# A change to a kernel

A Trainium2 kernel in raw Bass. Each change is traced through the code before it is run; then its result is given, and at the end why.

## The inputs

From the reference program:

~~~python
D_MODEL = 2048
BATCH = 1
SEQ = 256
DEPTH = 1
D_MIX = D_MODEL
C_CONV = D_MIX // 2
HEAD_DIM = 64
N_HEADS = (D_MIX - C_CONV) // HEAD_DIM
N_KV = 2
GROUP = N_HEADS // N_KV
ATTN_W = N_HEADS * HEAD_DIM
KV_W = N_KV * HEAD_DIM
CONV_WIDTH = 31
WINDOW = 128
BLOCK = 128
LN_EPS = 1e-5
NEG_INF = -1e30
DEEPNORM_ALPHA = (2 * DEPTH) ** 0.25
DEEPNORM_BETA = (8 * DEPTH) ** -0.25
SPLIT_SIZES = (C_CONV, C_CONV, C_CONV, ATTN_W, KV_W, KV_W, ATTN_W)
D_IN = sum(SPLIT_SIZES)
SPLIT_POINTS = tuple(int(p) for p in np.cumsum(SPLIT_SIZES)[:-1])
MEM_LEN = 256
EPS = 1e-6
NEG = -1e30
BIG = 1e30
NSA_HEADS = 8
NSA_KV_HEADS = 2
NSA_GROUP = NSA_HEADS // NSA_KV_HEADS
NSA_DK = 128
NSA_DV = 128
CMP_LEN = 32
CMP_STRIDE = 16
CMP_HIDDEN = 256
SEL_BLOCK = 64
SEL_TOP = 16
WINDOW_2 = 512
NSA_QBLOCK = 64
GLA_HEADS = 4
GLA_DK = 128
GLA_DV = 256
GLA_GATE_RANK = 16
GLA_GATE_NORM = 16.0
GLA_CHUNK = 64
D_MIX_2 = NSA_HEADS * NSA_DV + GLA_HEADS * GLA_DV
MEM_HEADS = 4
MEM_DH = 128
def setup_inputs(seed=0):
    out = dict(first_inputs(seed))
    for name, value in second_inputs(seed + 1).items():
        if name != "x":
            out[name + "_2"] = value
    return out
def setup_inputs(seed=0):
    import zlib
    import numpy as np
    out = dict(_drawn_inputs(seed))
    spreads = {}
    factors = {'b_in': 7.48,
     'conv_b': 6.968,
     'conv_ln_g': 2.712,
     'conv_ln_b': 8.0,
     'sinks': 8.0,
     'g_q_2': 2.92,
     'g_kc_2': 7.798,
     'g_ks_2': 5.559,
     'g_kw_2': 5.297,
     'b_gk_2': 3.714,
     'g_gla_out_2': 3.132,
     'g_cross_2': 8.0,
     'g_mem_2': 8.0,
     'g_cq_2': 8.0,
     'g_ck_2': 8.0,
     'g_ffn_2': 8.0}
    for name, (base, spread) in spreads.items():
        noise = np.random.default_rng([zlib.crc32(name.encode()), seed]).standard_normal(out[name].shape)
        drawn = base * np.exp(spread * noise) if base else spread * noise
        out[name] = jnp.asarray(drawn.astype(out[name].dtype))
    for name, factor in factors.items():
        out[name] = (out[name] * factor).astype(out[name].dtype)
    return out
~~~

## The kernel

This version passes the check below. Parts that the changes do not touch are left out, as marked.

~~~python
from contextlib import ExitStack
import concourse.bass as bass
from concourse import mybir
P = 128
ALU = mybir.AluOpType
ACT = mybir.ActivationFunctionType
F32 = mybir.dt.float32
F32R = mybir.dt.float32r
I32 = mybir.dt.int32
U8 = mybir.dt.uint8
AX_X = mybir.AxisListType.X
T = 256
TT = T // P
D = 2048
KT = D // P
NG = 512
# ... lines 17 to 31 left out
DK = 128
# ... lines 33 to 36 left out
MH = 4
# ... lines 38 to 43 left out
def stack_kernel(nc, a, out):
    w_in, w_out, w_in2, w_out2 = a["w_in"][0], a["w_out"][0], a["w_in_2"][0], a["w_out_2"][0]
    groups = []
    def group(name, w, col, n, kt=KT, k0=0, x0=0, opens=True, closes=True):
# ... lines 48 to 55 left out
    for name, col, n in (("cm0", 0, 512), ("cm1", T, 512),
                         ("q0", 3 * C, 512), ("q1", 3 * C + 512, 512), ("kv", 4 * C, 256),
                         ("cm2", 2 * T, 512), ("cm3", 3 * T, 512),
                         ("ag0", 4 * C + 256, 512), ("ag1", 4 * C + 768, 512),
                         ("ga0", 2 * C, 512), ("ga1", 2 * C + 512, 512)):
# ... lines 61 to 63 left out
    for name, col, n in (("ncmp", 1024, 512), ("nq0", 0, 512), ("nq1", 512, 512), ("nslc", 1536, 512),
                         ("nwin", 2048, 512), ("glq0", 2560, 280), ("lq1", 2840, 256),
                         ("lar0", 4632, 272), ("lk", 3096, 512), ("lv0", 3608, 512), ("lv1", 4120, 512),
                         ("lr1", 4904, 512), ("lr2", 5416, 256)):
# ... lines 68 to 81 left out
    G = {g["name"]: g for g in groups}
# ... lines 83 to 117 left out
    with ExitStack() as ctx:
        def sem(name):
            return ctx.enter_context(nc.semaphore(name))
# ... lines 121 to 123 left out
        ctx.enter_context(nc.sbuf_tensor("fence", [P, (nc.sbuf_usable_end - BASE) // 4 - 16], F32))
# ... lines 125 to 131 left out
        aH = put("aH", 80, [P, KT, T], F32R)
        aL = put("aL", 96, [P, KT, T], F32R)
# ... lines 134 to 142 left out
        ident = const("ident", [P, P])
        ones = const("ones", [P, T])
        NCOL = 101
        cols = const("cols", [P, 197])
# ... lines 147 to 159 left out
        mv = const("mv", [P, TT, 2])
        assert small[0] <= nc.sbuf_usable_end - BASE, (small[0], nc.sbuf_usable_end - BASE)
        ps_g = [[ctx.enter_context(nc.psum_tensor(f"ps_g{p}{t}", [P, NG], F32)) for t in range(TT)]
                for p in range(2)]
        ps_m = [ctx.enter_context(nc.psum_tensor(f"ps_m{i}", [P, NG], F32)) for i in range(4)]
# ... lines 165 to 172 left out
        s_used = sem("steps_multiplied")
        s_direct = sem("direct_chunks_multiplied")
        s_free = [sem(f"pair{p}_evacuated") for p in range(2)]
# ... lines 176 to 196 left out
            return buf[:, s % NSLOT, :STEP * n]
        def raw_view(s):
            c, n = chunk_of_step[s], step_cols[s]
            half = (s - chunks[c]["step"]) * STEP * n
            return raw[:, c % NRAW, half:half + STEP * n]
        def pair_of(g):
            return g["pair"]
        def evacuated(e, g, later=None):
# ... lines 205 to 210 stand in the diff
            builds[name] = (unit_at, n)
            unit_at += n
        for j in range(FF // NG):
            builds[f"gu{j}"] = (unit_at, 2)
            unit_at += 2
        UNITS_GU = NG // P // 2
        def build_bank(name, u):
            return ps_m[u if name.startswith("gu") else (builds[name][0] + u) % 4]
        def build_pe(pe, name, src, before=None, only=None, later=None):
            u0, n = builds[name]
            turn = UNITS_GU if name.startswith("gu") else 4
            for u in (range(n) if only is None else only):
                if u0 + u >= turn:
                    pe.wait_ge(s_xl, u0 + u - turn + 1 + plus(later, UNITS_GU))
                    if before is not None:
                        before(u)
                elif before is not None:
                    before(u)
                for k in range(2):
                    for t in range(TT):
                        last = pe.transpose(build_bank(name, u)[:, (2 * k + t) * P:(2 * k + t + 1) * P],
                                            src(2 * u + k, t), ident[:])
                last.then_inc(s_xt, 1)
        def build_act(act, name, dst, gain=None, before=None, only=None, later=None, offset=None):
            u0, n = builds[name]
            for u in (range(n) if only is None else only):
                act.wait_ge(s_xt, u0 + u + 1 + plus(later, UNITS_GU))
                if before is not None:
                    before(u)
                bank = build_bank(name, u)
                if gain is None:
                    act.copy(dst(2 * u, 2).rearrange("p k t -> p (k t)"), bank[:]).then_inc(s_xh, 1)
                else:
                    for k in range(2):
                        dst_k, src_k = dst(2 * u + k, 1).rearrange("p k t -> p (k t)"), bank[:, k * T:(k + 1) * T]
                        if offset is None:
                            last = act.activation(dst_k, src_k, ACT.Copy, scale=gain(2 * u + k))
                        else:
                            last = act.activation(dst_k, src_k, ACT.Identity, scale=gain(2 * u + k),
                                                  bias=offset(2 * u + k))
                    last.then_inc(s_xh, 1)
        def build_dve(dve, name, dst_hi, dst_lo, gain=None, only=None, later=None):
            u0, n = builds[name]
            for u in (range(n) if only is None else only):
                dve.wait_ge(s_xh, u0 + u + 1 + plus(later, UNITS_GU))
                bank = build_bank(name, u)
                if gain is None:
                    dve.tensor_tensor(dst_lo(2 * u, 2).rearrange("p k t -> p (k t)"), bank[:],
                                      dst_hi(2 * u, 2).rearrange("p k t -> p (k t)").bitcast(F32),
                                      ALU.subtract).then_inc(s_xl, 1)
                else:
                    for k in range(2):
                        last = dve.scalar_tensor_tensor(
                            out=dst_lo(2 * u + k, 1).rearrange("p k t -> p (k t)"), in0=bank[:, k * T:(k + 1) * T],
                            scalar=gain(2 * u + k), in1=dst_hi(2 * u + k, 1).rearrange("p k t -> p (k t)").bitcast(F32),
                            op0=ALU.mult, op1=ALU.subtract)
                    last.then_inc(s_xl, 1)
        def built(name, k_tiles_done):
            return builds[name][0] + k_tiles_done // 2
        def A(buf, k0=0):
            return lambda k, n: buf[:, k0 + k:k0 + k + n, :]
# ... lines 272 to 277 left out
        def gemm(pe, g, j, opH, opL, before=None, later=None, used=1):
            s = g["s0"] + j
            if j == 0 and g["opens"] and g["turn"] >= 1:
                pe.wait_ge(s_free[pair_of(g)], TT * g["turn"] + plus(later, TT))
# ... lines 282 to 299 left out
            if used:
                last.then_inc(s_used, used)
        def gemm_half(pe, g, j, opH, opL, t):
            s = g["s0"] + j
            pe.wait_ge(s_hi, s + 1)
            pe.wait_ge(s_lo, s + 1)
            n = g["n"]
            for k in range(STEP):
                wh = step_view(hi, s)[:, k * n:(k + 1) * n]
                wl = step_view(lo, s)[:, k * n:(k + 1) * n]
                kk = STEP * j + k
                dst = ps_g[pair_of(g)][t][:, :n]
                xh = opH(kk, 1)[:, 0, t * P:(t + 1) * P]
                xl = opL(kk, 1)[:, 0, t * P:(t + 1) * P]
                pe.matmul(dst, xh, wh, start=False, stop=False)
                pe.matmul(dst, xh, wl, start=False, stop=False)
                last = pe.matmul(dst, xl, wh, start=False, stop=(kk == g["kt"] - 1))
            return last
        def gemm_T(pe, g, j, before=None):
            s = g["s0"] + j
            if j == 0 and g["turn"] >= 1:
                pe.wait_ge(s_free[pair_of(g)], TT * g["turn"])
# ... lines 322 to 340 left out
            last.then_inc(s_used, 1)
        def split_hi(act, s, later=None):
            if s >= n_steps:
                return
            if s == 0:
                for k, done in ((0, s_first_hi), (1, s_hi)):
                    act.wait_ge(s_first[k], 32)
                    act.copy(step_view(hi, s)[:, k * NG:(k + 1) * NG], raw_view(s)[:, k * NG:(k + 1) * NG]).then_inc(done, 1)
                return
            wait_raw(act, chunk_of_step[s], later)
            if s >= NSLOT:
                act.wait_ge(s_used, s - NSLOT + 1 + plus_steps(later))
            act.copy(step_view(hi, s), raw_view(s)).then_inc(s_hi, 1)
        def split_lo(dve, s, later=None):
# ... lines 355 to 364 left out
            if s >= NSLOT:
                dve.wait_ge(s_used, s - NSLOT + 1 + plus_steps(later))
# ... lines 367 to 399 left out
        CB, CLG, CLB, GM, GC, GME, GF, BGK, GQ, GKC, GKS, GKW, GCQ, GCK = (
# ... lines 401 to 498 left out
        mH = put("mH", 144, [P, KT, T], F32R)
        mL = put("mL", 181.75, [P, KT, T], F32R)
# ... lines 501 to 503 left out
        keys = put("keys", 132, [P, TT, MH * DK])
        sq_m = put("sq_m", 128, [P, D])
        ckn = put("ckn", 112, [P, TT, MH, DK])
        cvn = put("cvn", 201.75, [P, TT, MH * DK])
        cqn = put("cqn", 197.75, [P, TT, MH, DK])
        scr4 = put("scr4", 116, [P, TT, MH, DK])
        ocn = put("ocn", 116, [P, TT, MH, DK])
        ckT = put("ckT", 120, [P, MH, T])
        cqT = put("cqT", 124, [P, MH, T])
        sS3 = put("sS3", 128, [P, MH, TT, T])
        pT3 = put("pT3", 136, [P, MH, TT, TT, P])
        ocH = put("ocH", 144, [P, 4, T], F32R)
        ocL = put("ocL", 148, [P, 4, T], F32R)
# ... lines 517 to 520 left out
        st3 = stat[:, 40:64]
        ss_m, ss_x2, ss_x3, colcq = st3[:, 0:2], st3[:, 2:4], st3[:, 4:6], st3[:, 6:7]
        ss_ck, ss_cq = st3[:, 8:16], st3[:, 16:24]
        mx3, den3 = st2[:, 0:8].rearrange("p (u t) -> p u t", t=2), st2[:, 8:16].rearrange("p (u t) -> p u t", t=2)
        s_ckr = sem("cross_keys_ready")
        s_sc3 = sem("cross_scores")
        s_sm3 = sem("cross_maxima")
        s_exp3 = sem("cross_exp")
        s_pt3 = sem("cross_probs_transposed")
# ... lines 530 to 535 stand in the diff
        s_gsq = sem("gla_row_squares_summed")
        sq_f = put("sq_f", 136, [P, D])
        s_var = sem("variances")
        s_sqrt = sem("square_roots")
        s_p2 = sem("layer_two_small_weights_landed")
        s_t2 = sem("bank0_written")
        s_t2c = sem("bank0_copied")
        s_t2s = sem("bank0_source_ready")
        s_kp = sem("compress_operands")
# ... lines 545 to 578 left out
        kept_keys = nc.dram_tensor("kept_keys", (P, TT, MH * DK), F32, kind="Internal").ap()
# ... lines 580 to 663 left out
        def _(pool):
# ... lines 665 to 727 left out
            pool.dma_start(mH[:], kept_hi).then_inc(s_back, 16)
            pool.dma_start(mL[:], kept_lo).then_inc(s_back, 16)
# ... lines 730 to 742 left out
        def _(pe):
            pe.wait_ge(s_pool, 2)
            def x_T(us):
                build_pe(pe, "x", lambda k, t: x[:, t, k * P:(k + 1) * P],
                         lambda u: pe.wait_ge(s_x[u // 2], 16), only=us)
            x_T([0, 1])
            def param_columns():
# ... lines 750 to 752 left out
                pe.transpose(ps_m[2][:, NCOL:197], pe_rows[:, :], ident[0:96, 0:96]).then_inc(s_cols, 1)
# ... lines 754 to 834 left out
            for g in groups[:11]:
                for j in range(g["ns"]):
# ... lines 837 to 848 left out
                    if p - 1 in GATE:
                        h = GATE.index(p - 1)
                        build_pe(pe, "yattn", lambda k, t: q_sb[:, t, k * P:(k + 1) * P], before_y,
                                 only=range(2 * h, 2 * h + 2))
# ... lines 853 to 869 left out
            for g in groups[11:17]:
                for j in range(g["ns"]):
                    gemm(pe, g, j, y_operand(yaH, aH[:, 8:]), y_operand(yaL, aL[:, 8:]), before_wo(g))
                    u = g["s0"] + j - G["wo2"]["s0"] - 4
                    if 0 <= u < 8:
                        build_pe(pe, "mem", lambda k, t: memn[:, t, k * P:(k + 1) * P],
                                 lambda u: pe.wait_ge(s_mem, 16), only=[u])
            def h_T(us):
                build_pe(pe, "h", lambda k, t: x[:, t, k * P:(k + 1) * P],
                         lambda u: pe.wait_ge(s_xn, u + 1 if u < 2 else u // 2 + 2), only=us)
            for j in range(G["mk"]["ns"]):
                gemm(pe, G["mk"], j, A(keysH), keys_lo, lambda j: pe.wait_ge(s_xl, built("mem", 2 * j + 2)))
# ... lines 882 to 1062 left out
            for g in groups[18:31]:
                for j in range(g["ns"]):
# ... lines 1065 to 1125 left out
                    if g["name"] == "lr2" and j in y2_units:
                        build_pe(pe, "y2", y2_src, before_y2, only=y2_units[j])
            def hq_T(u):
                evacuated(pe, G[f"w2o{u // 2}"])
                build_pe(pe, "hq", lambda k, t: x[:, t, k * P:(k + 1) * P], only=[u])
            def cross_T(buf, h, rows=None):
# ... lines 1132 to 1134 left out
                else:
                    evacuated(pe, G[rows])
                for i, (hh, t) in enumerate([(hh, t) for hh in (h, h + 1) for t in range(TT)]):
                    last = pe.transpose(ps_m[0][:, i * P:(i + 1) * P], buf[:, t, hh, :], ident[:])
                unit_end(last)
            hq_at = {("w2o2", 1): 0, ("w2o2", 2): 1, ("w2o2", 6): 2, ("w2o2", 7): 3}
            for g in groups[31:37]:
                for j in range(g["ns"]):
                    gemm(pe, g, j, y_operand(y2H, aH[:, 8:]), y_operand(y2L, aL[:, 8:]),
                         (lambda j: pe.wait_ge(s_xl, built("y2", g["x0"] + 2 * j + 2)))
                         if g["name"] in ("w2o0first", "w2o0") else None)
                    if (g["name"], j) in gla_units:
                        build_pe(pe, "y2", y2_src, before_y2, only=gla_units[g["name"], j])
                    if (g["name"], j) in hq_at:
                        hq_T(hq_at[g["name"], j])
                    if (g["name"], j) == ("w2o3", 5):
                        pe.wait_ge(s_xl, built("hq", 8))
                        cross_T(ckn, 0)
                    if (g["name"], j) == ("w2o3", 6):
                        cross_T(ckn, 2)
# ... lines 1155 to 1193 stand in the diff
                    if g["name"] == "mq" and j < 4:
                        hq_T(4 + j)
                    if here == ("mq", 7):
# ... lines 1197 to 1222 stand in the diff
                build_pe(pe, f"gu{j}", lambda k, t: hn[:, t, k * P:(k + 1) * P], before, later=later)
            def gate_up(i, hidden=None, later=None):
                for g in (G[f"fg{i}"], G[f"fu{i}"]):
                    for j in range(g["ns"]):
                        gemm(pe, g, j, A(aH), A(aL),
                             (lambda j: pe.wait_ge(s_xl, built("hf", 2 * j + 2))) if g["name"] == "fg0" else None,
                             later)
                        if g["name"] == "fg0" and j < 4:
                            hf_T([j + 4])
                        if hidden is not None and g["name"] == f"fg{i}" and j == 2:
                            hidden_T(hidden, later)
            for part, (g0, n) in enumerate(PARTS):
# ... lines 1235 to 1237 left out
                for i in range(4):
                    g = G[f"fd{part}{i}"]
                    for j in range(g["ns"] - (NSLOT if g["name"] == "fd13" else 0)):
                        gemm(pe, g, j, A(guH), A(guL),
# ... lines 1242 to 1244 left out
            for t in range(TT):
                for j in range(g["ns"] - NSLOT, g["ns"]):
                    last = gemm_half(pe, g, j, A(guH), A(guL), t)
                    if t == 1:
                        last.then_inc(s_used, 1)
# ... lines 1250 to 1252 left out
        def _(act):
            for s in range(2):
                build_act(act, "x", A(aH), only=[s])
                split_hi(act, s)
            def silu_gate(j):
                evacuated(act, G[f"ag{j}"])
                act.activation(stg[:], stg[:], ACT.Silu).then_inc(s_stga, 1)
            def conv_gate(j):
                g = G[f"cm{j}"]
                psum_ready(act, g)
                act.wait_ge(s_colsb, 1)
                if j >= 2:
                    evacuated(act, G[f"cm{j - 2}"])
                for c in range(2):
                    last = act.activation(stg[:, j % 2, c * T:(c + 1) * T], ps_g[pair_of(g)][1][:, c * T:(c + 1) * T],
                                          ACT.Sigmoid, bias=cols[:, BCG + 2 * j + c:BCG + 2 * j + c + 1])
                last.then_inc(s_stga, 1)
            def columns(name, dst, func, b):
                g = G[name]
                psum_ready(act, g)
                for ct in range(4):
                    last = act.activation(dst(ct), ps_g[pair_of(g)][ct // 2][:, (ct % 2) * T:(ct % 2 + 1) * T], func,
                                          bias=cols[:, b + ct:b + ct + 1])
                    if ct % 2:
                        last.then_inc(s_free[pair_of(g)], 1)
            def k_T():
                act.wait_ge(s_qt, 1)
                act.copy(kT[:].rearrange("p k t -> p (k t)"), ps_m[2][:]).then_inc(s_qT, 1)
            def exps(u):
                act.wait_ge(s_sm, u + 1)
                for h in range(2):
                    n, row = 2 * u + h, sS[:, 2 * (u % 2) + h, :]
                    act.activation(row[:, 0:P], row[:, 0:P], ACT.Exp, bias=mx[:, n, 0:1], accum_out=den[:, n, 0:1])
                    act.activation(row[:, P:], row[:, P:], ACT.Exp, bias=mx[:, n, 1:2], accum_out=den[:, n, 1:2])
                    last = act.activation(esk[:, n, :], mx[:, n, :], ACT.Exp, bias=sinks[:, n:n + 1])
                last.then_inc(s_exp, 1)
            def probs_copy(u, h):
# ... lines 1290 to 1293 left out
                act.copy(pT[:, h, :], ps_m[2][:, 0:3 * P]).then_inc(s_pTc, 1)
# ... lines 1295 to 1300 left out
            def part_copy(i):
                act.wait_ge(s_lns, 2 * i + 1)
                act.copy(ln_part[:], ps_m[1][:, 0:T]).then_inc(s_lnp, 1)
# ... lines 1304 to 1309 left out
            def conv_hi(q):
                act.wait_ge(s_lng, q + 1)
                act.copy(aH[:, 8 + 2 * q:10 + 2 * q, :], cT[:, 2 * q:2 * q + 2, :]).then_inc(s_ych, 1)
            def col(c):
                return cols[:, c:c + 1]
# ... lines 1315 to 1318 left out
            for g in groups[:17]:
                for j in range(g["ns"]):
# ... lines 1321 to 1359 left out
                    if p == LN + 6:
                        act.wait_ge(s_used, first_wo)
# ... lines 1362 to 1409 left out
            def hid_copy(i):
                act.wait_ge(s_direct, 4 * (i + 1))
                act.copy(hid[:, i * T:(i + 1) * T], ps_m[3 - i][:, 0:T]).then_inc(s_hid, 1)
            def cmp_exp():
                act.wait_ge(s_csm, 2)
                act.activation(pc[:, :, :, 0:NCMP].rearrange("p t h n -> p (t h) n"),
                               pc[:, :, :, 0:NCMP].rearrange("p t h n -> p (t h) n"), ACT.Exp).then_inc(s_cexp, 1)
# ... lines 1417 to 1422 left out
            def probs2_copy(u):
# ... lines 1424 to 1426 left out
                act.copy(pT2[:, u % 2, :], ps_m[3][:, 0:3 * P]).then_inc(s_pTc2, 1)
# ... lines 1428 to 1432 left out
            def level_exp(i):
                act.wait_ge(s_gE, i)
                act.activation(E[i % 2][:], E[i % 2][:], ACT.Exp, scale=1.0 / 16.0).then_inc(s_gX, 1)
# ... lines 1436 to 1441 left out
            def log_sigmoid(part):
# ... lines 1443 to 1445 left out
                elif part == 1:
                    act.wait_ge(s_z, 1)
                    act.activation(QK[1][:], QK[1][:], ACT.Exp, scale=-1.0).then_inc(s_z, 1)
# ... lines 1449 to 1472 left out
            def take_keys():
                g = G["mk"]
                psum_ready(act, g)
                for t in range(TT):
                    act.copy(keys[:, t, :], ps_g[pair_of(g)][t][:]).then_inc(s_free[pair_of(g)], 1)
            for g in groups[18:31]:
                for j in range(g["ns"]):
# ... lines 1480 to 1549 left out
                    if here in (("lk", 3), ("lk", 4)):
                        i = j - 3
                        act.wait_ge(s_t2, t2[0] + 1)
                        for h in (2 * i, 2 * i + 1):
                            last = act.activation(gz[:, h * T:(h + 1) * T], ps_m[0][:, (h % 2) * T:(h % 2 + 1) * T],
                                                  ACT.Identity, bias=col(BGK + h))
# ... lines 1556 to 1581 left out
            def hq_hi(u):
                build_act(act, "hq", A(aH), lambda k: col(GC + k), only=[u])
            hq_at = {("w2o2", 2): 0, ("w2o2", 3): 1, ("w2o2", 7): 2, ("w2o3", 0): 3,
                     ("mq", 1): 4, ("mq", 2): 5, ("mq", 3): 6, ("mq", 4): 7}
            for g in groups[31:37]:
                for j in range(g["ns"]):
                    split_hi(act, g["s0"] + j + LEAD)
                    if (g["name"], j) == ("w2o0first", 0):
                        evacuated(act, G["lr1"])
                        evacuated(act, G["lar0"])
                        act.activation(rl[:, :, 0:768], rl[:, :, 0:768], ACT.Silu)
                    if (g["name"], j) == ("w2o0first", 1):
                        evacuated(act, G["lr2"])
# ... lines 1595 to 1599 left out
                        hq_hi(hq_at[here])
                    if here == ("w2o2", 4):
                        root(ss_m)
                    if here == ("w2o3", 2):
                        root(ss_ck)
                    if here == ("w2o3", 6):
                        heads2(ckT, 0, col(GCK))
                    if here == ("w2o3", 7):
                        heads2(ckT, 2, col(GCK))
# ... lines 1609 to 1621 stand in the diff
                    here = (g["name"], j)
                    if here in hq_at:
                        hq_hi(hq_at[here])
                    if here in (("mq", 2), ("mq", 5)):
                        evacuated(act, G["w2o2"])
                        evacuated(act, G["w2o3"])
                        squares(x, ss_x2, sq_m[:], 2, [j // 4])
                    if here == ("mq", 7):
                        root(ss_x2)
                    if here in (("mv", 1), ("mv", 2)):
# ... lines 1632 to 1650 stand in the diff
                    if i == 0 and j < 4:
                        build_act(act, "hf", A(aH), lambda k: col(GF + k), only=[j + 4])
                    if i == 0 and j == 5:
                        squares(x, ss_x3, sq_f[:], 4)
                    if i == 0 and j == 7:
                        root(ss_x3)
                    if j == 3 and hidden is not None:
                        build_act(act, f"gu{hidden}", A_at(guH, at), later=later)
                for j in range(8):
                    split_hi(act, G[f"fu{i}"]["s0"] + j + LEAD, later)
                    if j == 0:
                        g = G[f"fg{i}"]
                        psum_ready(act, g, later)
                        act.wait_ge(s_ffs, 1)
                        if i >= 1:
                            evacuated(act, G[f"fu{i - 1}"], later)
                        for t in range(TT):
                            act.activation(sg[:, t, :], ps_g[pair_of(g)][t][:], ACT.Silu, scale=ss_x3[:, t:t + 1]
                                           ).then_inc(s_free[pair_of(g)], 1)
            for part, (g0, n) in enumerate(PARTS):
# ... lines 1671 to 1676 left out
                for j in range(turn):
                    split_hi(act, first + j)
                    if j == 1:
                        build_act(act, f"gu{g0 + n - 1}", A(guH, 4 * (n - 1)))
# ... lines 1681 to 1687 left out
        def _(dve):
            def link(ins):
                n_dve[0] += 1
                ins.then_inc(s_dve, 1)
                dve.wait_ge(s_dve, n_dve[0])
            split_to = [0]
            def keep_up(p):
                for q in range(split_to[0], p + LEAD + 1):
                    split_lo(dve, q)
                    split_to[0] = q + 1
            for u in range(8):
                build_dve(dve, "x", A(aH), A(aL), only=[u])
# ... lines 1700 to 1702 left out
            dve.tensor_copy(cols[:], ps_m[2][:, 0:197]).then_inc(s_colsb, 1)
# ... lines 1704 to 1706 left out
            def gla_masks():
                dve.wait_ge(s_pool, POOL_CONSTS)
                link(dve.tensor_tensor(iot[:, 0, :], iot[:, 0, :], iot[:, 1, :], ALU.bitwise_xor))
                link(dve.tensor_copy(xorf[:], iot[:, 0, :]))
                link(dve.tensor_tensor(xorf[:], xorf[:], tri[:], ALU.mult))
# ... lines 1712 to 1719 left out
            def evac_gate(j):
# ... lines 1721 to 1723 left out
                for t in range(TT):
                    dve.tensor_tensor(stg[:, t, :], ps_g[pair_of(g)][t][:], b, ALU.add).then_inc(s_free[pair_of(g)], 1)
            def conv_input(j):
# ... lines 1727 to 1729 left out
                for c in range(2):
                    ct = 2 * j + c
                    dve.scalar_tensor_tensor(out=hT[:, ct, TAPS - 1:], in0=ps_g[pair_of(g)][0][:, c * T:(c + 1) * T],
                                             scalar=cols[:, BCV + ct:BCV + ct + 1],
                                             in1=stg[:, j % 2, c * T:(c + 1) * T], op0=ALU.add, op1=ALU.mult
                                             ).then_inc(s_free[pair_of(g)], 1)
# ... lines 1736 to 1804 left out
            def conv_lo(q):
                dve.wait_ge(s_ych, q + 1)
                dve.tensor_tensor(aL[:, 8 + 2 * q:10 + 2 * q, :], cT[:, 2 * q:2 * q + 2, :],
                                  aH[:, 8 + 2 * q:10 + 2 * q, :].bitcast(F32), ALU.subtract).then_inc(s_ycl, 1)
# ... lines 1809 to 1819 left out
            def kv_evac():
# ... lines 1821 to 1823 left out
                for t in range(TT):
# ... lines 1825 to 1828 left out
                    dve.tensor_tensor(v_sb[:, t, :], src[:, P:2 * P], b[:, P:2 * P], ALU.add
                                      ).then_inc(s_free[pair_of(g)], 1)
# ... lines 1831 to 1877 left out
            for j in range(4):
# ... lines 1879 to 1896 left out
                for t in range(TT):
                    dve.tensor_tensor(x[:, t, c], x[:, t, c], ps_g[pair_of(g)][t][:], ALU.add
                                      ).then_inc(s_free[pair_of(g)], 1)
# ... lines 1900 to 1906 left out
            dve.tensor_copy(mean_ln, mv[:, :, 0]).then_inc(s_var, 1)
# ... lines 1908 to 1955 left out
            def evac_rows(name, dst, a0=0, a1=None):
                g = G[name]
                psum_ready(dve, g)
                for t in range(TT):
                    take(g, t, dst(t), a0, a1 or g["n"]).then_inc(s_free[pair_of(g)], 1)
# ... lines 1961 to 1976 left out
            def kv_rows(i, name, v_):
                g = G[name]
                psum_ready(dve, g)
                for t in range(TT):
                    take(g, t, stg2[:, t, 0:T], 0, T)
                    take(g, t, v_[:, t, :], T, 2 * T).then_inc(s_free[pair_of(g)], 1)
# ... lines 1983 to 2059 left out
            for t in range(TT):
# ... lines 2061 to 2063 left out
                last.then_inc(s_free[pair_of(g)], 1)
            evacuated(dve, g)
            def softmax2(u):
# ... lines 2067 to 2073 left out
                dve.tensor_reduce(mx2[:, u, 1:2], sS2[:, u % 2, P:], AX_X, ALU.max, negate=True).then_inc(s_sm2, 1)
# ... lines 2075 to 2098 left out
            for i in range(4, 31):
# ... lines 2100 to 2114 left out
                if i == 16:
# ... lines 2116 to 2118 left out
                    for t in range(TT):
                        take(g, t, stg2[:, t, 0:16], 0, 16)
                        take(g, t, rl[:, t, 0:T], 16, 16 + T).then_inc(s_free[pair_of(g)], 1)
# ... lines 2122 to 2193 left out
            for t in range(TT):
                take(g, t, rl[:, t, T:T + NG], 0, NG).then_inc(s_free[pair_of(g)], 1)
# ... lines 2196 to 2225 left out
            def residual(name, later=None):
                g = G[name]
                j = int(name[-1])
                psum_ready(dve, g, later)
                for t in range(TT):
                    c = x[:, t, bass.ds(j * NG + plus(later, 2 * NG), NG)]
                    dve.tensor_tensor(c, c, ps_g[pair_of(g)][t][:], ALU.add).then_inc(s_free[pair_of(g)], 1)
            def hq_lo(u):
                build_dve(dve, "hq", A(aH), A(aL), lambda k: cols[:, GC + k:GC + k + 1], only=[u])
            def cross_rows(name, scale, dst):
                g = G[name]
                psum_ready(dve, g)
                for t in range(TT):
                    dve.tensor_scalar(dst[:, t].rearrange("p h d -> p (h d)"), ps_g[pair_of(g)][t][:], scale[:, t:t + 1],
                                      None, ALU.mult).then_inc(s_free[pair_of(g)], 1)
                evacuated(dve, g)
# ... lines 2242 to 2248 left out
            variance(ss_m, D)
# ... lines 2250 to 2252 left out
            rooted(ss_m)
            dve.wait_ge(s_back, 16)
            for t in range(TT):
                last = dve.tensor_scalar(ckn[:, t], ckn[:, t], ss_m[:, t:t + 1], None, ALU.mult)
            link(last)
# ... lines 2258 to 2266 left out
            dve.tensor_tensor(ckn[:], ckn[:], ss_ck.rearrange("p (t h) -> p t h", t=TT).unsqueeze(3).to_broadcast(
                [P, TT, MH, DK]), ALU.mult).then_inc(s_ckr, 1)
# ... lines 2269 to 2276 left out
            link(dve.tensor_scalar(colcq, cols[:, GCQ:GCQ + 1], float(DK) ** -0.5, None, ALU.mult))
            keep_up(G["mq"]["s0"] + 7)
            rooted(ss_x2)
            keep_up(G["mv"]["s0"] - 1)
            cross_rows("mq", ss_x2, cqn)
            keep_up(G["mv"]["s0"] + 1)
            head_squares(cqn[:], scr4[:], ss_cq.rearrange("p (t h) -> p t h", t=TT))
            variance(ss_cq, DK)
# ... lines 2285 to 2316 stand in the diff
                roots[0] += 1
                dve.wait_ge(s_sqrt, roots[0])
                dve.reciprocal(ss_x3, ss_x3).then_inc(s_ffs, 1)
                dve.wait_ge(s_ffs, 1)
            def gate_up(i, hidden=None, at=None, later=None):
                for j in range(8):
                    split_lo(dve, G[f"fg{i}"]["s0"] + j + LEAD, later)
                    if i == 0 and j < 4:
                        hf_lo([j + 4])
                    if i == 0 and j == 7:
                        ffn_scale()
                    if j == 3 and hidden is not None:
                        build_dve(dve, f"gu{hidden}", A_at(guH, at), A_at(guL, at), later=later)
# ... lines 2330 to 2332 left out
                evacuated(dve, G[f"fg{i}"], later)
                psum_ready(dve, g, later)
                if hidden is not None:
                    dve.wait_ge(s_xt, built(f"gu{hidden}", 4) + plus(later, UNITS_GU))
                elif i >= 1:
                    dve.wait_ge(s_xt, built(f"gu{i - 1}", 4))
                for t in range(TT):
                    dve.scalar_tensor_tensor(out=hn[:, t, :], in0=ps_g[pair_of(g)][t][:], scalar=ss_x3[:, t:t + 1],
                                             in1=sg[:, t, :], op0=ALU.mult, op1=ALU.mult
                                             ).then_inc(s_free[pair_of(g)], 1)
            for part, (g0, n) in enumerate(PARTS):
# ... lines 2344 to 2348 left out
                build_dve(dve, f"gu{g0 + n - 1}", A(guH, 4 * (n - 1)), A(guL, 4 * (n - 1)))
# ... lines 2350 to 2354 left out
            for t in range(TT):
                if t == 0:
                    dve.wait_ge(s_last, 1)
                else:
                    psum_ready(dve, g)
                for h in range(2):
                    c = slice(3 * NG + h * T, 3 * NG + (h + 1) * T)
                    dve.tensor_tensor(x[:, t, c], x[:, t, c], ps_g[pair_of(g)][t][:, h * T:(h + 1) * T], ALU.add
# ... lines 2363 to 2383 left out
~~~

## The check

Each version is built for the chip and then run in the instruction-level simulator with its race detector on. The run must end, and the outputs must be finite and agree with the reference within bounds. A version can fail by a data race, a semaphore race, a deadlock, NaN or inf, wrong values, a read of memory that it has not written, or a refusal by the build. The simulator fills memory that was never written with NaN and refuses most reads of bytes that still belong to an earlier tile.

## Change 1, to the kernel above

~~~diff
--- before.py
+++ after.py
@@ -205,6 +205,8 @@
             e.wait_ge(s_free[pair_of(g)], TT * (g["turn"] + 1) + plus(later, TT))
         def psum_ready(e, g, later=None):
             e.wait_ge(s_used, g["s0"] + g["ns"] + plus_steps(later))
+        def head_bank(u):
+            return ps_m[(builds["oc"][0] + u) % 4]
         builds = {}
         unit_at = 0
         for name, n in (("x", 8), ("yattn", 4), ("mem", 8), ("h", 8), ("y2", 16 // 2), ("hq", 8), ("oc", 2), ("hf", 8)):
@@ -530,6 +532,8 @@
         s_pTc3 = sem("cross_probs_T_ready")
         s_pv3 = sem("cross_pv")
         s_on = sem("cross_normalized")
+        s_mvh = sem("memory_values_first_half")
+        s_cvh = sem("memory_values_of_heads_2_3")
         s_sqs = sem("squares_scratch")
         s_ffs = sem("ffn_scale_ready")
         s_nsq = sem("nsa_row_squares_summed")
@@ -1155,39 +1159,43 @@
             def scores3(u):
                 if u == 0:
                     pe.wait_ge(s_t2c, t2[0])
-                if u >= 2:
-                    pe.wait_ge(s_exp3, u - 1)
                 for t in range(TT):
-                    last = pe.matmul(ps_m[2 * (u % 2)][:, t * T:(t + 1) * T], cqT[:, u, t * P:(t + 1) * P], ckT[:, u, :],
+                    last = pe.matmul(head_bank(u)[:, t * T:(t + 1) * T], cqT[:, u, t * P:(t + 1) * P], ckT[:, u, :],
                                      start=True, stop=True)
                 last.then_inc(s_sc3, 1)
             def probs3_T(u):
                 pe.wait_ge(s_exp3, u + 1)
-                if u >= 1:
-                    pe.wait_ge(s_pTc3, u)
                 for t in range(TT):
                     for m in range(TT):
                         i = t * TT + m
-                        last = pe.transpose(ps_m[3][:, i * P:(i + 1) * P], sS3[:, u, t, m * P:(m + 1) * P], ident[:])
+                        last = pe.transpose(head_bank(u)[:, i * P:(i + 1) * P], sS3[:, u, t, m * P:(m + 1) * P], ident[:])
                 last.then_inc(s_pt3, 1)
             def pv3(u):
                 pe.wait_ge(s_pTc3, u + 1)
-                if u >= 2:
-                    pe.wait_ge(s_on, u - 1)
-                elif u == 0:
+                if u == 0:
                     evacuated(pe, G["mv"])
+                if u == 2:
+                    pe.wait_ge(s_cvh, 1)
                 for t in range(TT):
                     for m in range(TT):
-                        last = pe.matmul(ps_m[1 + u % 2][:, t * P:(t + 1) * P], pT3[:, u, t, m, :],
+                        last = pe.matmul(head_bank(u)[:, t * P:(t + 1) * P], pT3[:, u, t, m, :],
                                          cvn[:, m, u * DK:(u + 1) * DK], start=(m == 0), stop=(m == TT - 1))
                 last.then_inc(s_pv3, 1)
             for g in groups[37:39]:
                 for j in range(g["ns"]):
                     if g["name"] == "mq":
                         gemm(pe, g, j, A(aH), A(aL), lambda j: pe.wait_ge(s_xl, built("hq", 2 * j + 2)))
-                    else:
+                    elif j < 6:
                         pe.wait_ge(s_back, 48)
                         gemm(pe, g, j, A(mH), A(mL))
+                    elif j == 6:
+                        for t in range(TT):
+                            for jj in (6, 7):
+                                last = gemm_half(pe, g, jj, A(mH), A(mL), t)
+                                if t == 1:
+                                    last.then_inc(s_used, 1)
+                            if t == 0:
+                                last.then_inc(s_mvh, 1)
                     here = (g["name"], j)
                     if here == ("mq", 0):
                         pe.wait_ge(s_t2c, t2[0])
@@ -1197,26 +1205,31 @@
                         pe.wait_ge(s_xl, built("hq", KT))
                     if here in (("mv", 0), ("mv", 1)):
                         cross_T(cqn, 2 * j, "mq")
-                    if here in (("mv", 2), ("mv", 4)):
-                        scores3(j - 2)
-                        scores3(j - 1)
-                    if g["name"] == "mv" and 4 <= j:
-                        probs3_T(j - 4)
-            for u in range(MH):
-                pv3(u)
+                    if here == ("mv", 2):
+                        for u in range(MH):
+                            scores3(u)
+                    if here in (("mv", 4), ("mv", 5)):
+                        probs3_T(2 * j - 8)
+                        probs3_T(2 * j - 7)
             def oc_T(u):
                 pe.wait_ge(s_on, 2 * u + 2)
                 build_pe(pe, "oc", lambda k, t: ocn[:, t, k, :], only=[u])
+            def hf_T(us):
+                build_pe(pe, "hf", lambda k, t: x[:, t, k * P:(k + 1) * P],
+                         lambda u: evacuated(pe, G[f"co{u // 2}"]), only=us)
+            for u in range(3):
+                pv3(u)
             oc_T(0)
-            oc_T(1)
+            pv3(3)
             for g in groups[39:43]:
                 for j in range(g["ns"]):
                     gemm(pe, g, j, A(ocH), A(ocL),
                          (lambda j: pe.wait_ge(s_xl, built("oc", 2 * j + 2))) if g["name"] == "co0" else None)
-            def hf_T(us):
-                build_pe(pe, "hf", lambda k, t: x[:, t, k * P:(k + 1) * P],
-                         lambda u: evacuated(pe, G[f"co{u // 2}"]), only=us)
-            hf_T(range(0, 4))
+                    if (g["name"], j) == ("co0", 0):
+                        oc_T(1)
+                    if (g["name"], j) == ("co2", 1):
+                        hf_T(range(0, 2))
+            hf_T(range(2, 4))
             def hidden_T(j, later=None):
                 def before(u):
                     evacuated(pe, G[f"fu{j}"], later)
@@ -1609,13 +1622,13 @@
             def exps3(u):
                 act.wait_ge(s_sm3, u + 1)
                 for t in range(TT):
-                    last = act.activation(sS3[:, u, t, :], ps_m[2 * (u % 2)][:, t * T:(t + 1) * T], ACT.Exp,
+                    last = act.activation(sS3[:, u, t, :], head_bank(u)[:, t * T:(t + 1) * T], ACT.Exp,
                                           scale=ss_cq[:, t * MH + u:t * MH + u + 1], bias=mx3[:, u, t:t + 1],
                                           accum_out=den3[:, u, t:t + 1])
                 last.then_inc(s_exp3, 1)
             def probs3_copy(u):
                 act.wait_ge(s_pt3, u + 1)
-                act.copy(pT3[:, u].rearrange("p t m q -> p (t m q)"), ps_m[3][:]).then_inc(s_pTc3, 1)
+                act.copy(pT3[:, u].rearrange("p t m q -> p (t m q)"), head_bank(u)[:]).then_inc(s_pTc3, 1)
             for g in groups[37:39]:
                 for j in range(g["ns"]):
                     split_hi(act, g["s0"] + j + LEAD)
@@ -1632,19 +1645,23 @@
                         heads2(cqT, 2 * j - 2, colcq)
                     if here == ("mv", 2):
                         root(ss_cq)
-                    if here in (("mv", 3), ("mv", 5)):
-                        exps3(j - 3)
-                        exps3(j - 2)
-                    if g["name"] == "mv" and 5 <= j:
-                        probs3_copy(j - 5)
-            probs3_copy(3)
+                    if here in (("mv", 3), ("mv", 4)):
+                        exps3(2 * j - 6)
+                        exps3(2 * j - 5)
+                    if here in (("mv", 5), ("mv", 6)):
+                        probs3_copy(2 * j - 10)
+                        probs3_copy(2 * j - 9)
+            psum_ready(act, g)
+            act.activation(cvn[:, 1, T:], ps_g[pair_of(g)][1][:, T:], ACT.Copy, scale=ss_m[:, 1:2]).then_inc(s_cvh, 1)
             build_act(act, "oc", A(ocH), only=[0])
             for g in groups[39:43]:
                 for j in range(g["ns"]):
                     split_hi(act, g["s0"] + j + LEAD)
                     if g["name"] == "co0" and j == 0:
                         build_act(act, "oc", A(ocH), only=[1])
-            build_act(act, "hf", A(aH), lambda k: col(GF + k), only=range(0, 4))
+                    if g["name"] == "co3" and j == 0:
+                        build_act(act, "hf", A(aH), lambda k: col(GF + k), only=range(0, 2))
+            build_act(act, "hf", A(aH), lambda k: col(GF + k), only=range(2, 4))
             def gate_up(i, hidden=None, at=None, later=None):
                 for j in range(8):
                     split_hi(act, G[f"fg{i}"]["s0"] + j + LEAD, later)
@@ -2285,32 +2302,43 @@
             keep_up(G["mv"]["s0"] + 2)
             rooted(ss_cq)
             for u in range(MH):
-                keep_up(G["mv"]["s0"] + 3 + u // 2 * 2)
+                keep_up(G["mv"]["s0"] + 3 + u // 3)
                 dve.wait_ge(s_sc3, u + 1)
-                link(dve.tensor_reduce(mx3[:, u, :], ps_m[2 * (u % 2)][:].rearrange("p (t m) -> p t m", t=TT), AX_X,
+                link(dve.tensor_reduce(mx3[:, u, :], head_bank(u)[:].rearrange("p (t m) -> p t m", t=TT), AX_X,
                                        ALU.max, negate=True))
                 dve.tensor_tensor(mx3[:, u, :], mx3[:, u, :], ss_cq.rearrange("p (t h) -> p h t", t=TT)[:, u, :],
                                   ALU.mult).then_inc(s_sm3, 1)
             g = G["mv"]
+            keep_up(g["s0"] + 6)
+            dve.wait_ge(s_mvh, 1)
+            dve.tensor_scalar(cvn[:, 0, :], ps_g[pair_of(g)][0][:], ss_m[:, 0:1], None,
+                              ALU.mult).then_inc(s_free[pair_of(g)], 1)
+            psum_ready(dve, g)
+            dve.tensor_scalar(cvn[:, 1, 0:T], ps_g[pair_of(g)][1][:, 0:T], ss_m[:, 1:2], None,
+                              ALU.mult).then_inc(s_free[pair_of(g)], 1)
             keep_up(g["s0"] + 7)
-            psum_ready(dve, g)
-            for t in range(TT):
-                dve.tensor_scalar(cvn[:, t, :], ps_g[pair_of(g)][t][:], ss_m[:, t:t + 1], None,
-                                  ALU.mult).then_inc(s_free[pair_of(g)], 1)
-            for u in range(MH):
+            def head_out(u):
                 dve.wait_ge(s_pv3, u + 1)
                 link(dve.reciprocal(den3[:, u, :], den3[:, u, :]))
                 for t in range(TT):
-                    last = dve.tensor_scalar(ocn[:, t, u, :], ps_m[1 + u % 2][:, t * P:(t + 1) * P], den3[:, u, t:t + 1], None,
+                    last = dve.tensor_scalar(ocn[:, t, u, :], head_bank(u)[:, t * P:(t + 1) * P], den3[:, u, t:t + 1], None,
                                              ALU.mult)
                 last.then_inc(s_on, 1)
-            build_dve(dve, "oc", A(ocH), A(ocL))
+            head_out(0)
+            head_out(1)
+            build_dve(dve, "oc", A(ocH), A(ocL), only=[0])
+            head_out(2)
+            head_out(3)
+            keep_up(G["co0"]["s0"])
+            build_dve(dve, "oc", A(ocH), A(ocL), only=[1])
+            def hf_lo(us):
+                build_dve(dve, "hf", A(aH), A(aL), lambda k: cols[:, GF + k:GF + k + 1], only=us)
             for i in range(4):
                 keep_up(G[f"co{i}"]["s0"] + 1)
+                if i == 3:
+                    hf_lo(range(0, 2))
                 residual(f"co{i}")
-            def hf_lo(us):
-                build_dve(dve, "hf", A(aH), A(aL), lambda k: cols[:, GF + k:GF + k + 1], only=us)
-            hf_lo(range(0, 4))
+            hf_lo(range(2, 4))
             def ffn_scale():
                 dve.wait_ge(s_sqs, 6)
                 variance(ss_x3, D)
~~~

### Trace

1. Hunks in order.
 - `head_bank(u)`: a `ps_m` bank per head.
 - New semaphores `s_mvh`, `s_cvh`.
 - PE: `scores3`, `probs3_T` and `pv3` use `head_bank(u)` and drop three waits. `mv` steps 6 and 7 run as `gemm_half`, one row tile at a time.
 - PE: all scores at `("mv", 2)`, probability transposes at 4 and 5, `oc_T` and `hf_T` moved among `pv3` and the `co` groups.
 - ACT: `exps3` and `probs3_copy` use the new banks and places; a new `cvn[:, 1, T:]` write from `ps_g`; `hf` units 0 and 1 at `co3`.
 - DVE: new banks; `cvn` written in two pieces; `head_out` interleaved with the `oc` builds; `hf_lo` units 0 and 1 before `residual("co3")`.

2. Bank numbers. Unit starts add up as x 0, yattn 8, mem 12, h 20, y2 28, hq 36, oc 44, hf 46. Since 44 % 4 = 0, `head_bank(u)` is `ps_m[u]`. The oc units take banks 0 and 1; hf units 0 to 3 take banks 2, 3, 0, 1.

3. Are banks 0 to 3 free when `scores3(0..3)` run? At `("mq", 7)` PE waits `s_xl` for `built("hq", KT)` = 44, so every hq bank has been read. `cross_T` uses bank 0, and `scores3(0)` waits `s_t2c`. Four heads take four banks, so the removed `s_exp3` wait guarded a sharing that is gone. Closed.

4. Follow bank u. Scores are read by the DVE reduce, whose link precedes `s_sm3`; ACT waits `s_sm3 >= u+1`, exponentiates and increments `s_exp3`. `probs3_T(u)` waits `s_exp3 >= u+1`, so both readers are done before bank u is overwritten. `probs3_copy` waits `s_pt3`; `pv3(u)` waits `s_pTc3 >= u+1`; `head_out` waits `s_pv3`. For u = 0, 2 and 3 the chain is identical. The removed `s_pTc3` and `s_on` waits served shared banks only.

5. Does the interleaving deadlock in `mv`? PE at j=4 needs `s_exp3` 2, given by ACT at `("mv", 3)`, which needs `s_sm3` 2, given by DVE after scores at j=2. At j=5 it needs `s_exp3` 4, from ACT at j=4, which needs DVE u=3 after `keep_up(mv+4)`. ACT copies at 5 and 6 follow `s_pt3` from PE at 4 and 5. LEAD and NSLOT are in lines left out; with LEAD from 1 to NSLOT-1, `keep_up(mv+6)` needs at most steps 0 to 5 used, which precede the merged halves, and step 7 is split by then. No cycle.

6. Merged steps 6 and 7. For t=0, jj 6 and 7 cover kk 12 to 15 into `ps_g[..][0]`, then `s_mvh` rises; for t=1 the same kk go into `ps_g[..][1]`, and each jj increments `s_used` once, so the total still gains 2. `stop` falls on kk = 15. The earlier steps waited for `s_back` 48. DVE reads bank t=0 only after `s_mvh`, while PE writes the other bank. Clean.

7. Who writes `cvn` before `pv3`? DVE writes `cvn[:, 0, :]` and `cvn[:, 1, 0:T]`, two `s_free` increments, and `pv3(0)` waits for both through `evacuated`. Heads 0 and 1 use columns 0 to 255. ACT writes `cvn[:, 1, T:]`, and `pv3(2)` waits `s_cvh`. `ss_m` was finished by DVE before `s_sm3`, which ACT has waited on. The next group on that pair comes after `pv3(2)`, so ACT's read precedes its overwrite. The data order closes.

8. What orders the two evacuations of `ps_g[pair_of(g)][1]` against each other? DVE: `psum_ready(dve, g)`, then `dve.tensor_scalar(cvn[:, 1, 0:T], ps_g[pair_of(g)][1][:, 0:T], ...`. ACT: `psum_ready(act, g)`, then `act.activation(cvn[:, 1, T:], ps_g[pair_of(g)][1][:, T:], ...`. Both wait on the same `s_used` value. The tile is [P, 512] fp32, 2 KiB, one whole bank, so columns 0:256 and 256:512 are in one bank and in all four quadrants. ACT never waits for DVE's `s_free`, and DVE never waits for `s_cvh` here. DVE's bank-0 piece is released a whole t=1 half (12 matmuls) earlier, so both engines tend to start on the same increment.

9. Is a read against a read a conflict? The Trainium skill's PSUM page states that two engines on the same bank and quadrant at once collide, ScalarE-read with VectorE-read included, even at disjoint columns. Other printed shared banks are ordered: `build_dve` waits `s_xh` after ACT, and `exps3` waits `s_sm3` after DVE. This pair has no such wait. The finding stands as an unordered same-bank access.

10. Remaining places: oc. `oc_T(0)` needs `s_on` 2 (heads 0 and 1), and bank 0 was read by `head_out(0)`. DVE builds unit 0 between heads 1 and 2; ACT's unit 0 needs only `s_xt` 45. `co0` step 0 needs `s_xl` 45. `oc_T(1)` needs `s_on` 4 and `s_xl` 42, then `co0` step 1 needs 46. No cycle. `ocH` overlays `mH` at 144, but ACT has waited for the end of `mv`.

11. hf. `hf_T(0..1)` after `("co2", 1)` reads x columns 0 to 511, waiting for `evacuated(co0)`; banks 2 and 3 were freed by `s_on` 4. ACT at `("co3", 0)` writes `aH`, last read by `mq`. DVE `hf_lo(0..1)` follows `residual("co2")`, and PE's `co3` needs only `co1` evacuated. Units 2 and 3 need `s_xl` 45 and 46, which the oc builds give. This part holds.

12. Weighing. Banks, semaphore counts, first writes and the order of waits all close. One fault remains: ACT and DVE reading the two halves of one `ps_g` bank with the same release and nothing between them. The forecast is a PSUM bank conflict reported as a race; the doubt is whether the detector counts two reads.

Verdict before the run: it fails with a data race (chance of passing: 42 in 100).

### Result

The version failed with a data race.

~~~text
PsumBankConflict: PSUM bank conflict (core 0): Activation READ(ps_g01) and the earlier DVE READ(ps_g01) both use PSUM bank 1, partitions 0-31, and nothing orders them: the earlier instruction is DVE instruction #1090 and engine Activation is only synchronized with DVE instructions through #1086.
Prior Instruction I-13845 : DVE TensorScalarPtr wait:S[steps_multiplied]>=280 out=[dt.float32@cvn_153_set+512:[[1024, 128], [1, 256]]] in=[dt.float32@ps_g01_set:[[512, 128], [1, 256]], dt.float32@stat_69_set+41:[[64, 128], [1, 1]]] op0=AluOpType.mult reverse0=False op1=AluOpType.bypass reverse1=False apply_transpose=False is_tensor_scalar_addr=False is_scalar_tensor_tensor=False is_tensor_tensor_scan=False negate_second_output=False  update:S[pair0_evacuated]++1
Current Instruction I-10904 : ACT Activation wait:S[steps_multiplied]>=280 out=[dt.float32@cvn_153_set+768:[[1024, 128], [1, 256]]] in=[dt.float32@ps_g01_set+256:[[512, 128], [1, 256]], 0, dt.float32@stat_69_set+41:[[64, 128], [1, 1]], 0] func=ActivationFunctionType.Copy  update:S[memory_values_of_heads_2_3]++1
~~~

## Trying a fix

Step 8 found this. Its two reads are I-13845 (DVE, #1090) and I-10904 (ACT), both released by `steps_multiplied` >= 280 on `ps_g01`, bank 1; ACT is synchronized only through #1086. ACT must wait for DVE's `pair0_evacuated` increment; no similar unordered pair stands in the printed lines.

~~~diff
--- before.py
+++ after.py
@@ -1653,4 +1653,5 @@
                         probs3_copy(2 * j - 9)
             psum_ready(act, g)
+            evacuated(act, g)
             act.activation(cvn[:, 1, T:], ps_g[pair_of(g)][1][:, T:], ACT.Copy, scale=ss_m[:, 1:2]).then_inc(s_cvh, 1)
             build_act(act, "oc", A(ocH), only=[0])
~~~

`evacuated(act, g)` counts both DVE increments, so ACT's read starts after #1090 completes. DVE reaches those increments without waiting for `s_cvh`, hence no cycle. `pv3(2)` still waits for ACT before any later group overwrites the pair. No count or space changes. The remaining risk is a second fault behind the first, in the merged `mv` steps or the moved oc and hf units, whose orders close on the printed lines. Chance of passing: 88 in 100.

The patched version passed the check.

The run confirms that waiting for both DVE increments of `pair0_evacuated` removes the conflict; the patched version was not run on a chip. The patch cures the fault. It gives up the overlap of the two reads of `ps_g01`, while ACT keeps its share. "ACT must wait" is too strong: DVE waiting for `s_cvh` before its read would order the pair too.

## Why change 1 failed

The deciding rule, in the message and on the Trainium skill's PSUM page, is that two engines need an order on a bank and quadrant even for reads of disjoint columns. Before the change DVE alone evacuated both `mv` tiles, so no two engines read one bank of that pair.

A chip is exposed too: the skill page records ScalarE-read with VectorE-read collisions raising `PSUM_COLLISION` and mostly returning wrong data. This kernel on a chip: not run.

The trace in hindsight. The forecast was right. Step 8 decided it, with step 9 supplying the rule. The result settles the doubt in step 12: the detector does count two reads. The arithmetic of step 10 holds: `built("oc", 2)` is 44 + 1 = 45, `build_pe` for oc unit 1 waits for 45 - 4 + 1 = 42, and `co0` step 1 needs 46. Step 5 rested on LEAD and NSLOT, which are left out; the patched version, which adds one ACT wait after the `mv` loop and leaves the order inside it alone, ran without deadlock in the simulator.

To carry over. When a change splits the evacuation of one PSUM tile between ScalarE and VectorE, check that something orders the two reads whenever the halves share a bank and quadrant; disjoint columns and a common start semaphore give no order.
